# A change to a kernel

A Trainium2 kernel in Tile for eight cores. Each change is traced through the code before it is run; then its result is given, and at the end why.

## The inputs

From the reference program:

~~~python
D_MODEL = 1024
BATCH = 1
SEQ = 1024
DEPTH = 2
GRID_W = 64
CTX_LEN = 256
MIX_W = D_MODEL
N_MIXERS = 4
BR_W = MIX_W // N_MIXERS
HEAD_DIM = 64
RET_HEADS = BR_W // HEAD_DIM
SG_HEADS = BR_W // HEAD_DIM
GDN_HEADS = BR_W // HEAD_DIM
RET_CHUNK = 128
SG_CHUNK = 128
GDN_CHUNK = 64
CONV_W = 3
ROPE_BASE = 10000.0
EPS = 1e-6
SEGMENTS = (BR_W,) * 15 + (GDN_HEADS,) * 4
IN_W = 15 * BR_W + 4 * GDN_HEADS
kernel_name = 'hybrid_parallel_mixer_dit_block'
flip_time = functools.partial(jnp.flip, axis=1)
_drawn_inputs = setup_float32
def setup_float32(seed: int = 0) -> dict:
    key = jax.random.key(0)
    ks = jax.random.split(key, 18)
    def nrm(k, shape, s):
        return jax.random.normal(k, shape, jnp.float32) * s
    dt = jnp.exp(jax.random.uniform(ks[16], (DEPTH, 2, GDN_HEADS), jnp.float32,
                                    minval=math.log(1e-3), maxval=math.log(1e-1)))
    return {
        'x': nrm(ks[0], (BATCH, SEQ, D_MODEL), 1.0),
        'c': nrm(ks[1], (BATCH, D_MODEL), 1.0),
        'ctx': nrm(ks[2], (BATCH, CTX_LEN, D_MODEL), 1.0),
        'c_ctx': nrm(ks[3], (D_MODEL,), 1.0),
        'w_mod': nrm(ks[4], (DEPTH, D_MODEL, 3 * D_MODEL), 0.5 * D_MODEL ** -0.5),
        'b_mod': nrm(ks[5], (DEPTH, 3 * D_MODEL), 0.02),
        'g_pre': 1.0 + nrm(ks[6], (DEPTH, D_MODEL), 0.02),
        'g_post': 1.0 + nrm(ks[7], (DEPTH, D_MODEL), 0.02),
        'w_in': nrm(ks[8], (DEPTH, D_MODEL, IN_W), D_MODEL ** -0.5),
        'w_out': nrm(ks[9], (DEPTH, MIX_W, D_MODEL), MIX_W ** -0.5),
        'ret_norm_g': 1.0 + nrm(ks[10], (DEPTH, BR_W), 0.02),
        'sg_w': nrm(ks[11], (DEPTH, SG_HEADS, SG_CHUNK, SG_CHUNK), SG_CHUNK ** -0.5),
        'sg_b': 1.0 + nrm(ks[12], (DEPTH, SG_HEADS, SG_CHUNK), 0.1),
        'sc_conv_w': nrm(ks[13], (DEPTH, CONV_W, BR_W), CONV_W ** -0.5),
        'gdn_conv_w': nrm(ks[14], (DEPTH, CONV_W, 3 * BR_W), CONV_W ** -0.5),
        'gdn_a_log': jnp.log(jax.random.uniform(ks[15], (DEPTH, 2, GDN_HEADS), jnp.float32, minval=1.0, maxval=16.0)),
        'gdn_dt_bias': dt + jnp.log(-jnp.expm1(-dt)),
        'gdn_norm_g': 1.0 + nrm(ks[17], (DEPTH, HEAD_DIM), 0.02),
    }
def setup_float32(seed=0):
    import zlib
    import numpy as np
    out = dict(_drawn_inputs(seed))
    spreads = {}
    factors = {'g_pre': 3.583,
     'g_post': 6.805,
     'ret_norm_g': 8.0,
     'sg_b': 4.108,
     'gdn_a_log': 2.736,
     'gdn_norm_g': 8.0}
    for name, (base, spread) in spreads.items():
        noise = np.random.default_rng([zlib.crc32(name.encode()), seed]).standard_normal(out[name].shape)
        drawn = base * np.exp(spread * noise) if base else spread * noise
        out[name] = __import__('jax').numpy.asarray(drawn.astype(out[name].dtype))
    for name, factor in factors.items():
        out[name] = (out[name] * factor).astype(out[name].dtype)
    return out
def setup_inputs():
    return {k: jnp.asarray(v).astype(jnp.bfloat16) for k, v in setup_float32(0).items()}
~~~

## The kernel

This version passes the check below.

~~~python
import numpy as np
import ml_dtypes
from concourse import bass, mybir
ACT = mybir.ActivationFunctionType
OP = mybir.AluOpType
AX = mybir.AxisListType
BF = mybir.dt.bfloat16
F32 = mybir.dt.float32
EPS = 1e-6
GROUP = [list(range(8))]
FQ = 388
CH = 10
LVL = (2, 4, 8, 16)
NBC = 13
def input_shard_spec():
    eight = ("core_a", "core_b", "hbm")
    return {
        "x": (None, eight, None),
        "w_mod": (None, None, eight),
        "b_mod": (None, eight),
    }
def _tables():
    bf = ml_dtypes.bfloat16
    i = np.arange(128)
    A, B = i[:, None], i[None, :]
    cb = np.zeros((8, 128, NBC, 128), np.float32)
    cf = np.zeros((8, 128, 132), np.float32)
    inv = 10000.0 ** (-np.arange(16) / 16.0)
    for p in range(8):
        d, h = p // 4, p % 4
        le = (A <= B) if d == 0 else (A >= B)
        gt = (A > B) if d == 0 else (A < B)
        cb[p, :, 0] = le
        cb[p, :, 1] = gt
        cb[p, :, 2] = np.where(gt, 0, -30000.0)
        cb[p, :, 3] = np.where(le, 0, -30000.0)
        cb[p, :, 4] = np.eye(128)
        lo = lambda s: ((A // (2 * s) == B // (2 * s)) & (A // s % 2 == 1) & (B // s % 2 == 0)).astype(np.float32)
        low = lambda s: lo(s) if d == 0 else lo(s).T
        cb[p, :, 5] = -low(1)
        cb[p, :, 6] = -low(1).T
        for n, s in enumerate(LVL):
            cb[p, :, 7 + n] = -low(s).T
        cb[p, :, 11] = -(A // 32 != B // 32).astype(np.float32)
        gam = 1.0 - 2.0 ** (-5.0 - h)
        df = (B - A) if d == 0 else (A - B)
        cb[p, :, 12] = np.where(le, gam ** np.maximum(df, 0).astype(np.float64), 0) * 0.125
        t = p * 128 + i
        for half, pos in ((0, t // 64), (1, t % 64)):
            ang = pos[:, None] * inv
            cf[p, :, half * 32 : half * 32 + 16] = np.cos(ang)
            cf[p, :, half * 32 + 16 : half * 32 + 32] = np.cos(ang)
            cf[p, :, 64 + half * 32 : 64 + half * 32 + 16] = -np.sin(ang)
            cf[p, :, 64 + half * 32 + 16 : 64 + half * 32 + 32] = np.sin(ang)
        cf[p, :, 128] = gam ** (127.0 - i if d == 0 else i) * 0.125
        cf[p, :, 129] = gam ** (i + 1.0 if d == 0 else 128.0 - i)
        cf[p, :, 130] = gam**128
    sel = np.zeros((4, 2, 128), np.float32)
    for t in range(2):
        for f in range(128):
            sel[2 * t + f // 64, t, f] = 1
    return cb.astype(bf), cf, sel.astype(bf)
def kernel(tc, ins, outs):
    nc = tc.nc
    out = outs[0]
    cbn, cfn, seln = _tables()
    cb_d = nc.inline_tensor(cbn.reshape(8 * 128, NBC * 128), name="cbtab")
    cf_d = nc.inline_tensor(cfn.reshape(8 * 128, 132), name="cftab")
    sel_d = nc.inline_tensor(seln.reshape(4, 256), name="seltab")
    pid = nc.partition_id()
    pool_cm = tc.sbuf_pool(name="sb", bufs=1)
    wk_cm = tc.sbuf_pool(name="wk", bufs=2)
    psA_cm = tc.psum_pool(name="psA", bufs=5)
    psB_cm = tc.psum_pool(name="psB", bufs=3)
    with pool_cm as P, wk_cm as W2, psA_cm as PA, psB_cm as PB:
        uid = [0]
        def sb(shape, dt=BF, tag=None, pool=None):
            uid[0] += 1
            n = tag or f"t{uid[0]}"
            return (pool or P).tile(list(shape), dt, name=f"{n}_{uid[0]}", tag=n)
        def psa(shape, dt=F32):
            uid[0] += 1
            return PA.tile(list(shape), dt, name=f"pa{uid[0]}", tag="pa")
        def psb(shape, dt=F32):
            uid[0] += 1
            return PB.tile(list(shape), dt, name=f"pb{uid[0]}", tag="pb")
        tog = [0]
        def evac(o, i):
            tog[0] ^= 1
            if tog[0]:
                nc.vector.tensor_copy(out=o, in_=i)
            else:
                nc.scalar.copy(out=o, in_=i)
        def mm(o, l, r, s, e):
            nc.tensor.matmul(o, lhsT=l, rhs=r, start=s, stop=e, skip_group_check=True)
        V, S, GP = nc.vector, nc.scalar, nc.gpsimd
        def tt(o, a, b, op, eng=None):
            (eng or V).tensor_tensor(out=o, in0=a, in1=b, op=op)
        def rsq(o, i, add):
            V.tensor_scalar(out=o, in0=i, scalar1=add, scalar2=None, op0=OP.add)
            GP.tensor_tensor(out=o, in0=o, in1=mhalf[0 : o.shape[0], 0:1].to_broadcast(list(o.shape)), op=OP.pow)
        mhalf = sb([128, 1], F32)
        V.memset(mhalf[:], -0.5)
        x_tm = sb([128, 1024], tag="X")
        nc.sync.dma_start(out=x_tm[:], in_=ins["x"][0])
        c_tm = sb([32, 1024], tag="XTt")
        for c in range(2):
            nc.sync.dma_start(out=c_tm[c * 16 : c * 16 + 16, :], in_=ins["ctx"][0][bass.ds(pid * 16 + c * 128, 16), :])
        cb = sb([128, NBC, 128])
        nc.sync.dma_start(out=cb[:].rearrange("p a b -> p (a b)"), in_=cb_d[bass.ds(pid * 128, 128), :])
        cf = sb([128, 132], F32)
        nc.sync.dma_start(out=cf[:], in_=cf_d[bass.ds(pid * 128, 128), :])
        sel = sb([4, 2, 128])
        nc.scalar.dma_start(out=sel[:].rearrange("p a b -> p (a b)"), in_=sel_d[:, :])
        pv = sb([128, 128])
        V.memset(pv[:], 0.0)
        LR = 47
        for l in range(2):
            r = l * LR
            q = nc.scalar
            q.dma_start(out=pv[r : r + 8, :], in_=ins["g_pre"][l].rearrange("(a b) -> a b", b=128))
            q.dma_start(out=pv[r + 8 : r + 16, :], in_=ins["g_post"][l].rearrange("(a b) -> a b", b=128))
            q.dma_start(out=pv[r + 16 : r + 18, :], in_=ins["ret_norm_g"][l].rearrange("(a b) -> a b", b=128))
            q.dma_start(out=pv[r + 18 : r + 24, :], in_=ins["sc_conv_w"][l].rearrange("w (a b) -> (w a) b", b=128))
            q.dma_start(out=pv[r + 24 : r + 42, :], in_=ins["gdn_conv_w"][l].rearrange("w (a b) -> (w a) b", b=128))
            for j in range(2):
                q.dma_start(out=pv[r + 42 : r + 43, j * 64 : j * 64 + 64], in_=ins["gdn_norm_g"][l : l + 1, :])
            q.dma_start(out=pv[r + 43 : r + 46, :], in_=ins["b_mod"][l].rearrange("(a b) -> a b", b=128))
        nc.scalar.dma_start(out=pv[94:102, :], in_=ins["c"][0].rearrange("(a b) -> a b", b=128))
        nc.scalar.dma_start(out=pv[102:110, :], in_=ins["c_ctx"].rearrange("(a b) -> a b", b=128))
        bc = sb([128, 4, 8])
        nc.scalar.dma_start(
            out=bc[:, 0:2, :],
            in_=ins["gdn_a_log"].rearrange("l d h -> (l d h)").unsqueeze(0).to_broadcast([128, 16]).rearrange("p (l f) -> p l f", l=2),
        )
        nc.scalar.dma_start(
            out=bc[:, 2:4, :],
            in_=ins["gdn_dt_bias"].rearrange("l d h -> (l d h)").unsqueeze(0).to_broadcast([128, 16]).rearrange("p (l f) -> p l f", l=2),
        )
        sgb = sb([4, 2, 128])
        nc.scalar.dma_start(out=sgb[:], in_=ins["sg_b"].rearrange("l h i -> h l i"))
        wm = [None, None]
        wmv = ins["w_mod"].rearrange("l (k p) c -> l p k c", p=128)
        win = ins["w_in"].rearrange("l (k p) c -> l p k c", p=128)
        wov = ins["w_out"].rearrange("l (k p) c -> l p k c", p=128)
        for l in range(2):
            wm[l] = sb([128, 8, 384], tag=("LM", "QKT")[l])
        wA, wB, wC, wO, sgw = [None] * 2, [None] * 2, [None] * 2, [None] * 2, [None] * 2
        def load_w(l):
            wA[l] = sb([128, 8, 768], tag="wA")
            wB[l] = sb([128, 8, 1040], tag="wB")
            wC[l] = sb([128, 8, 2048], tag="wC")
            wO[l] = sb([128, 8, 1024], tag="wO")
            sgw[l] = sb([128, 4, 128], tag="sgw")
            for k in range(0, 8, 4):
                nc.sync.dma_start(out=wA[l][:, k : k + 4], in_=win[l][:, k : k + 4, 0:768])
            for k in range(0, 8, 2):
                nc.sync.dma_start(out=wB[l][:, k : k + 2], in_=win[l][:, k : k + 2, 2816:3856])
            nc.sync.dma_start(out=sgw[l][:], in_=ins["sg_w"][l].rearrange("h i j -> i h j"))
            for k in range(0, 8):
                nc.sync.dma_start(out=wC[l][:, k], in_=win[l][:, k, 768:2816])
            for k in range(0, 8, 2):
                nc.sync.dma_start(out=wO[l][:, k : k + 2], in_=wov[l][:, k : k + 2])
        ID = cb[:, 4]
        ones = sb([128, 128])
        V.memset(ones[:], 1.0)
        pvT_p = psa([128, 128], BF)
        nc.tensor.transpose(pvT_p[:], pv[:], ID)
        PV = sb([128, 128], F32)
        V.tensor_copy(out=PV[:], in_=pvT_p[:])
        cT = sb([128, 16])
        S.activation(out=cT[:], in_=PV[:, 94:110], func=ACT.Silu)
        cTv = cT[:].rearrange("p (v k) -> p k v", v=2)
        GS, SH, GG = [None] * 2, [None] * 2, [None] * 2
        def modulation(l):
            nc.sync.dma_start(out=wm[l][:], in_=wmv[l])
            md = psa([128, 3, 2])
            for j in range(3):
                for k in range(8):
                    mm(md[:, j, :], wm[l][:, k, j * 128 : j * 128 + 128], cTv[:, k, :], k == 0, k == 7)
            ms = sb([128, 3, 2], F32)
            tt(ms[:], md[:], PV[:, l * LR + 43 : l * LR + 46].unsqueeze(2).to_broadcast([128, 3, 2]), OP.add)
            ma = sb([128, 8, 6], F32)
            with tc.collective(replica_groups=GROUP, shared_outs=[ma[:]], sems=1) as cc:
                (r,) = cc.sems
                inc = cc.remote_dma_broadcast_einops(ma[:], ms[:].rearrange("p j v -> p (j v)"), remote_sem=r, repeat="R p f -> S p R f")
                cc.wait_inc(r, inc, acquire=[ma[:]])
            mo = sb([128, 2, 24], F32)
            for v in range(2):
                V.tensor_copy(
                    out=mo[:, v, :].rearrange("p (r j) -> p r j", j=3), in_=ma[:].rearrange("p r (j v) -> p r j v", v=2)[:, :, :, v]
                )
            gs = sb([128, 2, 8], F32)
            gg = sb([128, 2, 8], F32)
            gp = PV[:, l * LR : l * LR + 8].unsqueeze(1).to_broadcast([128, 2, 8])
            gq = PV[:, l * LR + 8 : l * LR + 16].unsqueeze(1).to_broadcast([128, 2, 8])
            V.tensor_scalar(out=gs[:], in0=mo[:, :, 8:16], scalar1=1.0, scalar2=32.0, op0=OP.add, op1=OP.mult)
            tt(gs[:], gs[:], gp, OP.mult)
            V.tensor_scalar(out=gg[:], in0=mo[:, :, 16:24], scalar1=32.0, scalar2=None, op0=OP.mult)
            tt(gg[:], gg[:], gq, OP.mult)
            GS[l], SH[l], GG[l] = gs, mo, gg
        modulation(0)
        load_w(0)
        XT = sb([128, 8, 160], F32)
        xp = psa([128, 8, 128], BF)
        for k in range(8):
            nc.tensor.transpose(xp[:, k, :], x_tm[:, k * 128 : k * 128 + 128], ID)
        V.tensor_copy(out=XT[:, :, 0:128], in_=xp[:])
        xp2 = psa([128, 8, 32], BF)
        for k in range(8):
            nc.tensor.transpose(xp2[:, k, :], c_tm[:, k * 128 : k * 128 + 128], ID[0:32, 0:32])
        S.copy(out=XT[:, :, 128:160], in_=xp2[:])
        modulation(1)
        hE = sb([128, 10, 8, 6])
        GP.memset(hE[:], 0.0)
        Wn = sb([128, CH, 128])
        GP.memset(Wn[:], 0.0)
        S2 = sb([128, CH, 128])
        GP.memset(S2[:], 0.0)
        Sc = sb([128, CH + 1, 64])
        GP.memset(Sc[:], 0.0)
        cC = sb([128, CH], F32)
        V.tensor_copy(out=cC[0:64, :], in_=cf[0:64, 130:131].to_broadcast([64, CH]))
        AB = sb([128, 8, FQ])
        OB = sb([128, 8, 128])
        OC = sb([128, 2, 128])
        def layer(l):
            last = l == 1
            NT = 128 if last else 160
            pr = l * LR
            gs, mo, gg = GS[l], SH[l], GG[l]
            dg = sb([128, 24, 128], tag="dg")
            for n in range(24):
                GP.tensor_scalar(out=dg[:, n, :], in0=ID, scalar1=PV[:, pr + 18 + n : pr + 19 + n], scalar2=None, op0=OP.mult)
            nea = sb([128, 8], F32, tag="nea")
            S.activation(out=nea[:], in_=bc[:, l, :], func=ACT.Exp)
            V.tensor_scalar(out=nea[:], in0=nea[:], scalar1=-1.0, scalar2=None, op0=OP.mult)
            sq = sb([128, 8, 160], tag="PR")
            S.activation(out=sq[:], in_=XT[:], func=ACT.Square)
            ssp = psa([128, 160])
            for k in range(8):
                mm(ssp[:], ones[:], sq[:, k, :], k == 0, k == 7)
            rst = sb([128, 160], F32, tag="rst")
            rsq(rst[:], ssp[:], 1024.0 * EPS)
            xn = sb([128, 8, 160], F32, tag="G2")
            tt(xn[:], XT[:], rst[:].unsqueeze(1).to_broadcast([128, 8, 160]), OP.mult)
            hT = sb([128, 8, 166], tag="hT")
            for k in range(8):
                V.tensor_scalar(
                    out=hT[:, k, 1:129], in0=xn[:, k, 0:128], scalar1=gs[:, 0, k : k + 1], scalar2=mo[:, 0, k : k + 1], op0=OP.mult, op1=OP.add
                )
                S.activation(
                    out=hT[:, k, 130:166].rearrange("p (c t) -> p c t", c=2)[:, :, 1:17],
                    in_=xn[:, k, 128:160].rearrange("p (c t) -> p c t", c=2),
                    func=ACT.Identity,
                    scale=gs[:, 1, k : k + 1],
                    bias=mo[:, 1, k : k + 1],
                )
            ed = sb([128, 8, 6], tag="ed")
            hc = hT[:, :, 130:166].rearrange("p k (c t) -> p k c t", c=2)
            edc = ed[:, :, 2:6].rearrange("p k (c t) -> p k c t", c=2)
            GP.tensor_copy(out=ed[:, :, 0:1], in_=hT[:, :, 1:2])
            GP.tensor_copy(out=ed[:, :, 1:2], in_=hT[:, :, 128:129])
            GP.tensor_copy(out=edc[:, :, :, 0], in_=hc[:, :, :, 1])
            GP.tensor_copy(out=edc[:, :, :, 1], in_=hc[:, :, :, 16])
            with tc.collective(replica_groups=GROUP, shared_outs=[hE[:, 1:9]], sems=1) as cc:
                (r,) = cc.sems
                inc = cc.remote_dma_broadcast_einops(hE[:, 1:9], ed[:], remote_sem=r, repeat="R p k t -> S p R k t")
                cc.wait_inc(r, inc, acquire=[hE[:, 1:9]])
            lo = hE[:, bass.ds(pid, 1)]
            hi = hE[:, bass.ds(pid + 2, 1)]
            V.tensor_copy(out=hT[:, :, 0:1], in_=lo[:, 0, :, 1:2])
            V.tensor_copy(out=hc[:, :, :, 0], in_=lo[:, 0, :, 2:6].rearrange("p k (c t) -> p k c t", c=2)[:, :, :, 1])
            V.tensor_copy(out=hT[:, :, 129:130], in_=hi[:, 0, :, 0:1])
            V.tensor_copy(out=hc[:, :, :, 17], in_=hi[:, 0, :, 2:6].rearrange("p k (c t) -> p k c t", c=2)[:, :, :, 0])
            hl = lambda k: hT[:, k, 1:129]
            hx = sb([128, 8, 32], tag="hx")
            GP.tensor_copy(out=hx[:].rearrange("p k (c t) -> p k c t", c=2), in_=hc[:, :, :, 1:17])
            AC = sb([32, 8, FQ], tag="G2")
            rq = psa([128, 512])
            for k in range(8):
                mm(rq[:], hl(k), wA[l][:, k, 0:512], k == 0, k == 7)
            rv = psa([128, 256])
            for k in range(8):
                mm(rv[:], hl(k), wA[l][:, k, 512:768], k == 0, k == 7)
            ABf = AB[:, 0:4, 0:256].rearrange("p h (a f) -> p a h f", a=2)
            rqv = rq[:].rearrange("p (g f) -> p g f", f=64)
            ra = sb([128, 8, 64], F32, tag="PR")
            rb = sb([128, 8, 64], F32, tag="PG")
            tt(ra[:], rqv, cf[:, 0:64].unsqueeze(1).to_broadcast([128, 8, 64]), OP.mult)
            rq4 = rq[:].rearrange("p (g a b f) -> p g a b f", a=2, b=2, f=16)
            rb4 = rb[:].rearrange("p g (a b f) -> p g a b f", a=2, b=2)
            sn = cf[:, 64:128].rearrange("p (a b f) -> p a b f", a=2, b=2)
            for b in range(2):
                tt(
                    rb4[:, :, :, b, :],
                    rq4[:, :, :, 1 - b, :],
                    sn[:, :, b, :].unsqueeze(1).to_broadcast([128, 8, 2, 16]),
                    OP.mult,
                )
            for a in range(2):
                tt(
                    AB[:, 0:4, a * 128 : a * 128 + 64],
                    ra[:, a * 4 : a * 4 + 4, :],
                    rb[:, a * 4 : a * 4 + 4, :],
                    OP.add,
                    GP,
                )
            S.copy(out=AB[:, 0:4, 256:320], in_=rv[:].rearrange("p (h f) -> p h f", f=64))
            cq = psa([32, 512])
            for k in range(8):
                mm(cq[:], hx[:, k], wA[l][:, k, 0:512], k == 0, k == 7)
            cv = psa([32, 256])
            for k in range(8):
                mm(cv[:], hx[:, k], wA[l][:, k, 512:768], k == 0, k == 7)
            for a in range(2):
                S.copy(out=AC[:, 0:4, a * 128 : a * 128 + 64], in_=cq[:, a * 256 : a * 256 + 256].rearrange("p (h f) -> p h f", f=64))
            S.copy(out=AC[:, 0:4, 256:320], in_=cv[:].rearrange("p (h f) -> p h f", f=64))
            for n, (np_, lh, dst) in enumerate(((128, hl, AB), (32, lambda k: hx[:, k], AC))):
                ap = psa([np_, 16])
                for k in range(8):
                    mm(ap[:], lh(k), wB[l][:, k, 1024:1040], k == 0, k == 7)
                xa = sb([np_, 8], F32, tag=f"xa{n}")
                tt(xa[:], ap[:, 0:8], bc[0:np_, 2 + l, :], OP.add)
                nx = sb([np_, 8], F32, tag=f"nx{n}")
                V.scalar_tensor_tensor(out=nx[:], in0=xa[:], scalar=-1.0, in1=xa[:], op0=OP.mult, op1=OP.min)
                S.activation(out=nx[:], in_=nx[:], func=ACT.Exp)
                S.activation(out=nx[:], in_=nx[:], func=ACT.Ln, bias=1.0)
                V.scalar_tensor_tensor(out=xa[:], in0=xa[:], scalar=0.0, in1=nx[:], op0=OP.max, op1=OP.add)
                tt(xa[:], xa[:], nea[0:np_, :], OP.mult)
                V.tensor_copy(out=dst[:, :, 384], in_=xa[:])
                tt(dst[:, :, 385], xa[:], dst[:, :, 384], OP.subtract)
                th = sb([np_, 8], F32, tag=f"th{n}")
                S.activation(out=th[:], in_=ap[:, 8:16], func=ACT.Tanh, scale=0.5)
                V.tensor_scalar(out=th[:], in0=th[:], scalar1=0.5, scalar2=0.5, op0=OP.mult, op1=OP.add)
                V.tensor_copy(out=dst[:, :, 386], in_=th[:])
                tt(dst[:, :, 387], th[:], dst[:, :, 386], OP.subtract)
            pg = sb([128, 6, 166], tag="E")
            for g in range(2):
                gp_ = psa([128, 3, 166])
                for t in range(3):
                    for k in range(8):
                        mm(gp_[:, t, :], wB[l][:, k, (g * 3 + t) * 128 : (g * 3 + t) * 128 + 128], hT[:, k, :], k == 0, k == 7)
                evac(pg[:, g * 3 : g * 3 + 3, :], gp_[:])
            sg6 = sb([128, 6, 166], tag="ET")
            for g in range(2):
                cp = psa([128, 3, 164])
                for t in range(3):
                    for i in range(3):
                        mm(cp[:, t, :], dg[:, 6 + i * 6 + g * 3 + t, :], pg[:, g * 3 + t, i : i + 164], i == 0, i == 2)
                th = sb([128, 3, 164], F32, tag="X")
                S.activation(out=th[:], in_=cp[:], func=ACT.Tanh, scale=0.5)
                V.scalar_tensor_tensor(out=sg6[:, g * 3 : g * 3 + 3, 0:164], in0=th[:], scalar=1.0, in1=cp[:], op0=OP.add, op1=OP.mult)
            sgc = sb([128, 6, 32], tag="sgc")
            GP.tensor_copy(
                out=sgc[:].rearrange("p g (c t) -> p g c t", c=2),
                in_=sg6[:, :, 130:166].rearrange("p g (c t) -> p g c t", c=2)[:, :, :, 0:16],
            )
            for n, (np_, dst) in enumerate(((128, AB), (32, AC))):
                tm = psa([np_, 768], BF)
                for t in range(6):
                    if n == 0:
                        src = sg6[:, t, 0:128]
                    else:
                        src = sgc[:, t, :]
                    nc.tensor.transpose(tm[:, t * 128 : t * 128 + 128], src, ID)
                s2 = sb([np_, 8, 64], F32, tag=("LT", "o21")[n])
                S.activation(out=s2[:].rearrange("p a b -> p (a b)"), in_=tm[:, 0:512], func=ACT.Square)
                ss = sb([np_, 8], F32, tag=f"ss{n}")
                V.tensor_reduce(out=ss[:], in_=s2[:], axis=AX.X, op=OP.add)
                rsq(ss[:], ss[:], 4.0 * EPS)
                V.tensor_scalar(out=ss[:, 0:4], in0=ss[:, 0:4], scalar1=0.125, scalar2=None, op0=OP.mult)
                for a in range(2):
                    tt(
                        dst[:, 0:4, a * 128 + 64 : a * 128 + 128],
                        tm[:, a * 256 : a * 256 + 256].rearrange("p (h f) -> p h f", f=64),
                        ss[:, a * 4 : a * 4 + 4].unsqueeze(2).to_broadcast([np_, 4, 64]),
                        OP.mult,
                    )
                S.mul(out=dst[:, 0:4, 320:384], in_=tm[:, 512:768].rearrange("p (h f) -> p h f", f=64), mul=0.5)
                V.tensor_copy(out=dst[:, 4:8, 0:384], in_=dst[:, 0:4, 0:384])
            RB = sb([128, CH, FQ], tag="RB")
            with tc.collective(replica_groups=GROUP, shared_outs=[RB[:]], sems=2) as cc:
                r1, r2 = cc.sems
                i1 = cc.remote_dma_broadcast_einops(RB[:, 2:10], AB[:], remote_sem=r1, rearrange="R p S f -> S p R f")
                i2 = cc.remote_dma_broadcast_einops(
                    RB[:, 0:2], AC[:], remote_sem=r2, rearrange="R (c p) S f -> S (R p) c f", sizes={"c": 2}
                )
                cc.wait_inc(r1, i1, acquire=[RB[:, 2:10]])
                cc.wait_inc(r2, i2, acquire=[RB[:, 0:2]])
            ghl = sb([128, 2, CH], tag="ghl")
            V.tensor_copy(out=ghl[:], in_=RB[:, :, 384:386].rearrange("p c n -> p n c"))
            be_ = sb([128, CH], F32, tag="be")
            tt(be_[:], RB[:, :, 386], RB[:, :, 387], OP.add)
            be = be_[:]
            G2 = sb([128, 2, CH, 128], tag="G2")
            for n in range(2):
                tt(
                    G2[:, n],
                    ghl[:, n].unsqueeze(2).to_broadcast([128, CH, 128]),
                    cb[:, 1].unsqueeze(1).to_broadcast([128, CH, 128]),
                    OP.mult,
                    V if n == 0 else GP,
                )
            cp = psa([128, 3, CH])
            for n, lh in enumerate((cb[:, 0], cb[:, 1], ones[:])):
                for q in range(2):
                    mm(cp[:, n, :], lh, ghl[:, q], q == 0, q == 1)
            eg = sb([128, 3, CH], F32, tag="eg")
            S.activation(out=eg[:], in_=cp[:], func=ACT.Exp)
            V.tensor_copy(out=cC[64:128, :], in_=eg[64:128, 2, :])
            bg = sb([128, CH], F32, tag="bg")
            tt(bg[:], be, eg[:, 0], OP.mult)
            QS = sb([128, CH, 128], tag="QS")
            KT = sb([128, CH, 128], tag="KT")
            VB = sb([128, CH, 128], tag="VB")
            bcol = lambda a: a.unsqueeze(2).to_broadcast([128, CH, 64])
            V.tensor_scalar(out=QS[:, :, 0:64], in0=RB[:, :, 0:64], scalar1=cf[:, 129:130], scalar2=None, op0=OP.mult)
            tt(QS[:, :, 64:128], RB[:, :, 64:128], bcol(eg[:, 0]), OP.mult, GP)
            V.tensor_scalar(out=KT[:, :, 0:64], in0=RB[:, :, 128:192], scalar1=cf[:, 128:129], scalar2=None, op0=OP.mult)
            tt(KT[:, :, 64:128], RB[:, :, 192:256], bcol(eg[:, 1]), OP.mult, GP)
            tt(VB[:, :, 0:64], RB[:, :, 320:384], bcol(be), OP.mult)
            tt(VB[:, :, 64:128], RB[:, :, 192:256], bcol(bg[:]), OP.mult)
            QKT = sb([128, CH, 3, 128], tag="QKT")
            for c in range(0, CH, 2):
                tp = psa([128, 2, 3, 128], BF)
                for j in range(2):
                    for n, src in enumerate((RB[:, c + j, 0:128], RB[:, c + j, 128:256], QS[:, c + j, :])):
                        nc.tensor.transpose(tp[:, j, n, :], src, ID)
                evac(QKT[:, c : c + 2], tp[:])
            E = sb([128, CH, 128], tag="E")
            ET = sb([128, CH, 128], tag="ET")
            L = sb([128, CH, 128], tag="L")
            LT = sb([128, CH, 128], tag="LT")
            PR = sb([128, CH, 128], tag="PR")
            PG = sb([128, CH, 128], tag="PG")
            LM = sb([128, 4, CH, 128], tag="LM")
            LO = sb([128, CH, 128], tag="LO")
            X = sb([128, CH, 128], tag="X")
            XTt = sb([128, CH, 128], tag="XTt")
            U = sb([128, CH, 128], tag="QS")
            NN = sb([128, CH, 128], tag="ET")
            s0 = sb([128, CH, 128], tag="E")
            UW = sb([128, CH, 128], tag="L")
            batches = [(0, 4), (4, 7), (7, 10)]
            kg = lambda c: QKT[64:128, c, 1, :]
            for a, b in batches:
                nb = b - a
                bb = lambda m: cb[:, m].unsqueeze(1).to_broadcast([128, nb, 128])
                sl = slice(a, b)
                pe = psa([128, nb, 128])
                mm(pe[:], cb[:, 0], G2[:, 0, sl], True, False)
                mm(pe[:], cb[:, 0], G2[:, 1, sl], False, False)
                mm(pe[:], ID, bb(2), False, True)
                S.activation(out=E[:, sl], in_=pe[:], func=ACT.Exp)
                tt(E[:, sl], E[:, sl], be[:, sl].unsqueeze(2).to_broadcast([128, nb, 128]), OP.mult, GP)
                pt = psa([128, nb, 128])
                mm(pt[:], ID, bb(3), True, False)
                for c in range(a, b):
                    mm(pt[:, c - a], G2[:, 0, c], cb[:, 0], False, False)
                    mm(pt[:, c - a], G2[:, 1, c], cb[:, 0], False, True)
                S.activation(out=ET[:, sl], in_=pt[:], func=ACT.Exp)
                kk = psa([128, nb, 128])
                for c in range(a, b):
                    mm(kk[:, c - a], kg(c), kg(c), True, True)
                tt(L[:, sl], kk[:], E[:, sl], OP.mult)
                lp = psa([128, nb, 128], BF)
                for c in range(a, b):
                    nc.tensor.transpose(lp[:, c - a], L[:, c], ID)
                S.copy(out=LT[:, sl], in_=lp[:])
                p1 = psa([128, nb, 128])
                for c in range(a, b):
                    mm(p1[:, c - a], QKT[0:64, c, 1, :], QKT[0:64, c, 0, :], True, True)
                tt(PR[:, sl], p1[:], bb(12), OP.mult)
                p2 = psa([128, nb, 128])
                for c in range(a, b):
                    mm(p2[:, c - a], kg(c), QKT[64:128, c, 0, :], True, True)
                tt(PG[:, sl], p2[:], ET[:, sl], OP.mult)
                tt(X[:, sl], L[:, sl], bb(5), OP.mult)
                tt(X[:, sl], X[:, sl], bb(4), OP.add)
                tt(XTt[:, sl], LT[:, sl], bb(6), OP.mult)
                tt(XTt[:, sl], XTt[:, sl], bb(4), OP.add)
                for n in range(4):
                    tt(LM[:, n, sl], LT[:, sl], bb(7 + n), OP.mult, GP)
                tt(LO[:, sl], L[:, sl], bb(11), OP.mult, GP)
            for n in range(4):
                for a, b in batches:
                    nb = b - a
                    sl = slice(a, b)
                    pu = psa([128, nb, 128])
                    mm(pu[:], ID, cb[:, 4].unsqueeze(1).to_broadcast([128, nb, 128]), True, False)
                    for c in range(a, b):
                        mm(pu[:, c - a], LM[:, n, c], X[:, c], False, True)
                    evac(U[:, sl], pu[:])
                for a, b in batches:
                    nb = b - a
                    sl = slice(a, b)
                    if n < 3:
                        px = psa([128, nb, 128])
                        for c in range(a, b):
                            mm(px[:, c - a], XTt[:, c], U[:, c], True, True)
                        evac(X[:, sl], px[:])
                    px = psa([128, nb, 128])
                    for c in range(a, b):
                        mm(px[:, c - a], U[:, c], XTt[:, c], True, True)
                    evac(XTt[:, sl], px[:])
            for a, b in batches:
                nb = b - a
                sl = slice(a, b)
                ps = psa([128, nb, 128])
                for c in range(a, b):
                    mm(ps[:, c - a], XTt[:, c], VB[:, c], True, True)
                evac(s0[:, sl], ps[:])
                ps = psa([128, nb, 128])
                for c in range(a, b):
                    mm(ps[:, c - a], LO[:, c], XTt[:, c], True, True)
                evac(NN[:, sl], ps[:])
            for it in range(3):
                for a, b in batches:
                    sl = slice(a, b)
                    src = s0 if it == 0 else UW
                    ps = psa([128, b - a, 128])
                    mm(ps[:], ID, s0[:, sl], True, False)
                    for c in range(a, b):
                        mm(ps[:, c - a], NN[:, c], src[:, c], False, True)
                    evac(UW[:, sl], ps[:])
            for a, b in ((0, 5), (5, 10)):
                ps = psa([128, b - a, 64])
                for c in range(a, b):
                    mm(ps[64:128, c - a, :], UW[:, c, 64:128], KT[:, c, 64:128], True, True)
                V.tensor_scalar(out=Wn[64:128, a:b, 64:128], in0=ps[64:128], scalar1=-1.0, scalar2=None, op0=OP.mult)
            for a, b in batches:
                ps = psa([128, b - a, 128])
                for c in range(a, b):
                    mm(ps[64:128, c - a, :], UW[:, c, 64:128], PG[:, c], True, True)
                V.scalar_tensor_tensor(
                    out=QKT[64:128, a:b, 2, :], in0=ps[64:128], scalar=-1.0, in1=QKT[64:128, a:b, 2, :], op0=OP.mult, op1=OP.add
                )
            BB = sb([128, CH, 64], tag="BB")
            for a, b in ((0, 5), (5, 10)):
                ps = psa([128, b - a, 64])
                for c in range(a, b):
                    mm(ps[0:64, c - a, :], KT[:, c, 0:64], RB[:, c, 256:320], True, True)
                    mm(ps[64:128, c - a, :], KT[:, c, 64:128], UW[:, c, 0:64], True, True)
                evac(BB[:, a:b], ps[:])
            d = pid // 4
            for n in range(CH):
                m = (1 - 2 * n) if n < 2 else (11 - 2 * n)
                ix = d * m + n
                m2 = (1 - 2 * (n + 1)) if n + 1 < 2 else (11 - 2 * (n + 1))
                ps = psa([128, 64])
                mm(ps[:], ID, BB[:, bass.ds(ix, 1), :], True, False)
                mm(ps[:], Wn[:, bass.ds(ix, 1), :], Sc[:, n], False, True)
                if n < CH - 1:
                    V.scalar_tensor_tensor(
                        out=Sc[:, n + 1, :],
                        in0=Sc[:, n, :],
                        scalar=cC[:, bass.ds(ix, 1)],
                        in1=ps[:],
                        op0=OP.mult,
                        op1=OP.add,
                    )
                GP.tensor_copy(out=S2[0:64, bass.ds(ix, 1), 0:64], in_=Sc[0:64, n : n + 1, :])
                GP.tensor_copy(out=S2[64:128, bass.ds(ix, 1), 64:128], in_=Sc[64:128, n : n + 1, :])
            for a, b in ((0, 2), (2, 6), (6, 10)):
                if last and a == 0:
                    continue
                ps = psa([128, b - a, 128])
                for c in range(a, b):
                    mm(ps[:, c - a, 0:64], PR[:, c], RB[:, c, 256:320], True, False)
                    mm(ps[:, c - a, 64:128], PG[:, c], UW[:, c, 0:64], False, False)
                    mm(ps[:, c - a, :], QKT[:, c, 2, :], S2[:, c], False, True)
                evac(OC[:] if a == 0 else OB[:, a - 2 : b - 2], ps[:])
            OL = sb([128, 8, 128], tag="OL")
            OX = sb([32, 8, 128], tag="OX")
            with tc.collective(replica_groups=GROUP, shared_outs=[OL[:], OX[:]], sems=2) as cc:
                r1, r2 = cc.sems
                i1 = cc.remote_dma_broadcast_einops(OL[:], OB[:], remote_sem=r1, rearrange="R p S f -> S p R f")
                if not last:
                    i2 = cc.remote_dma_broadcast_einops(
                        OX[:], OC[:], remote_sem=r2, rearrange="R (S p) c f -> S (c p) R f", sizes={"c": 2, "S": 8}
                    )
                cc.wait_inc(r1, i1, acquire=[OL[:]])
                if not last:
                    cc.wait_inc(r2, i2, acquire=[OX[:]])
            yT = sb([128, 8, 160], tag="yT")
            hw = hT[:, :, 0:166]
            def fm(cols, n0, w):
                ps = psb([128, len(cols), w])
                for t, (wt, c0) in enumerate(cols):
                    for k in range(8):
                        mm(ps[:, t, :], wt[:, k, c0 : c0 + 128], hw[:, k, n0 : n0 + w], k == 0, k == 7)
                return ps
            def toks(ap):
                return ap[:, :, 1:129], ap[:, :, 130:166].rearrange("p n (c t) -> p n c t", c=2)[:, :, :, 1:17]
            Wd = 130 if last else 166
            z4 = sb([128, 4, 166], tag="z4")
            def silu2(dst, cols):
                ps = fm(cols, 0, Wd)
                th = sb([128, 2, 166], F32, tag="zth", pool=W2)
                S.activation(out=th[:, :, 0:Wd], in_=ps[:], func=ACT.Tanh, scale=0.5)
                V.scalar_tensor_tensor(out=dst, in0=th[:, :, 0:Wd], scalar=1.0, in1=ps[:], op0=OP.add, op1=OP.mult)
            for t in range(2):
                src, off = ((wC[l], 0), (wB[l], 768))[t]
                silu2(z4[:, 2 * t : 2 * t + 2, 0:Wd], [(src, off), (src, off + 128)])
            up = fm([(wC[l], 256), (wC[l], 384)], 0, Wd)
            gu = sb([128, 2, 166], tag="gu")
            S.activation(out=gu[:, :, 0:Wd], in_=up[:], func=ACT.Gelu_apprx_tanh)
            vns = []
            for n, (np_, lh) in enumerate(((128, hl), (32, lambda k: hx[:, k]))):
                if last and n:
                    continue
                vp = psb([np_, 256])
                for k in range(8):
                    mm(vp[:], lh(k), wC[l][:, k, 512:768], k == 0, k == 7)
                gv = sb([np_, 256], F32, tag=f"gv{n}")
                S.activation(out=gv[:], in_=vp[:], func=ACT.Gelu_apprx_tanh)
                st = sb([np_, 6], F32, tag=f"st{n}")
                V.bn_stats(out=st[:], in_=gv[:])
                mv = sb([np_, 2], F32, tag=f"mv{n}")
                V.bn_aggr(out=mv[:], in_=st[:])
                rsq(mv[:, 1:2], mv[:, 1:2], EPS)
                vn = sb([np_, 256], tag=f"vn{n}")
                V.tensor_scalar(out=vn[:], in0=gv[:], scalar1=mv[:, 0:1], scalar2=mv[:, 1:2], op0=OP.subtract, op1=OP.mult)
                vns.append(vn)
            sgT = sb([128, 4, 128], tag="sgT")
            sp = psb([128, 4, 128], BF)
            for h in range(4):
                nc.tensor.transpose(sp[:, h], sgw[l][:, h], ID)
            V.tensor_copy(out=sgT[:], in_=sp[:])
            gz = sb([128, 2, 166], tag="gz")
            silu2(gz[:, :, 0:Wd], [(wC[l], 768), (wC[l], 896)])
            tt(gz[:, :, 0:Wd], gz[:, :, 0:Wd], gu[:, :, 0:Wd], OP.mult, GP)
            gzl, gzc = toks(gz[:])
            sp = psb([128, 2, 128])
            for t in range(2):
                mm(sp[:, t], sel[:, t], sgb[:, l], True, False)
                for j in range(2):
                    h = 2 * t + j
                    mm(sp[j * 64 : j * 64 + 64, t], vns[0][:, h * 64 : h * 64 + 64], sgT[:, h], False, True)
            V.scalar_tensor_tensor(out=yT[:, 2:4, 0:128], in0=sp[:], scalar=0.5, in1=gzl, op0=OP.mult, op1=OP.mult)
            if not last:
                vx = sb([128, 2, 256], tag="vx")
                with tc.collective(replica_groups=GROUP, shared_outs=[vx[:]], sems=1) as cc:
                    (r,) = cc.sems
                    inc = cc.remote_dma_broadcast_einops(vx[:], vns[1][:], remote_sem=r, repeat="R (c p) f -> S (R p) c f", sizes={"c": 2})
                    cc.wait_inc(r, inc, acquire=[vx[:]])
                sgS = sb([128, 4, 16], tag="sgS")
                GP.tensor_copy(out=sgS[:], in_=sgT[:, :, bass.ds(pid * 16, 16)])
                sbS = sb([4, 16], tag="sbS")
                GP.tensor_copy(out=sbS[:], in_=sgb[:, l, bass.ds(pid * 16, 16)])
                sp = psb([128, 2, 2, 16])
                for t in range(2):
                    for c in range(2):
                        mm(sp[:, t, c], sel[:, t], sbS[:], True, False)
                        for j in range(2):
                            h = 2 * t + j
                            mm(sp[j * 64 : j * 64 + 64, t, c], vx[:, c, h * 64 : h * 64 + 64], sgS[:, h], False, True)
                for t in range(2):
                    V.scalar_tensor_tensor(
                        out=yT[:, 2 + t, 128:160].rearrange("p (c t) -> p c t", c=2),
                        in0=sp[:, t], scalar=0.5, in1=gzc[:, t], op0=OP.mult, op1=OP.mult,
                    )
            cps = fm([(wC[l], 1280), (wC[l], 1408)], 0, Wd)
            cs = sb([128, 2, 166], tag="cs")
            S.copy(out=cs[:, :, 0:Wd], in_=cps[:])
            hps = fm([(wC[l], 1536), (wC[l], 1664)], 0, Wd)
            ch = sb([128, 2, 166], tag="ch")
            tt(ch[:, :, 0:Wd], hps[:], cs[:, :, 0:Wd], OP.mult)
            bz = sb([128, 2, 166], tag="bz")
            silu2(bz[:, :, 0:Wd], [(wC[l], 1792), (wC[l], 1920)])
            bps = fm([(wC[l], 1024), (wC[l], 1152)], 0, Wd)
            tt(bz[:, :, 0:Wd], bps[:], bz[:, :, 0:Wd], OP.mult)
            bzl, bzc = toks(bz[:])
            cvp = psb([128, 2, 166])
            for t in range(2):
                for i in range(3):
                    mm(cvp[:, t, 1 : Wd - 1], dg[:, i * 2 + t, :], ch[:, t, i : i + Wd - 2], i == 0, i == 2)
            V.scalar_tensor_tensor(out=yT[:, 4:6, 0:128], in0=cvp[:, :, 1:129], scalar=0.5, in1=bzl, op0=OP.mult, op1=OP.mult)
            if not last:
                for t in range(2):
                    V.scalar_tensor_tensor(
                        out=yT[:, 4 + t, 128:160].rearrange("p (c t) -> p c t", c=2),
                        in0=cvp[:, t, 130:166].rearrange("p (c t) -> p c t", c=2)[:, :, 1:17],
                        scalar=0.5, in1=bzc[:, t], op0=OP.mult, op1=OP.mult,
                    )
            ng = sb([128, 3], F32, tag="ng")
            V.tensor_scalar(out=ng[:, 0:2], in0=PV[:, pr + 16 : pr + 18], scalar1=0.5, scalar2=None, op0=OP.mult)
            V.tensor_scalar(out=ng[:, 2:3], in0=PV[:, pr + 42 : pr + 43], scalar1=0.5, scalar2=None, op0=OP.mult)
            zl, zc = toks(z4[:])
            for n, (np_, src) in enumerate(((128, OL), (32, OX))):
                if last and n:
                    continue
                os_ = sb([np_, 8, 64], F32, tag=("KT", "os1")[n])
                osf = os_[:].rearrange("p g f -> p (g f)")
                tt(osf, src[:, 0:4].rearrange("p h f -> p (h f)"), src[:, 4:8].rearrange("p h f -> p (h f)"), OP.add)
                o2 = sb([np_, 8, 64], F32, tag=("VB", "o21")[n])
                S.activation(out=o2[:].rearrange("p g f -> p (g f)"), in_=osf, func=ACT.Square)
                sm = sb([np_, 8], F32, tag=f"sm{n}")
                V.tensor_reduce(out=sm[:], in_=os_[:], axis=AX.X, op=OP.add)
                sv = sb([np_, 8], F32, tag=f"sv{n}")
                V.tensor_reduce(out=sv[:], in_=o2[:], axis=AX.X, op=OP.add)
                smv = sm[:].rearrange("p (h m) -> p h m", m=2)
                V.memset(smv[:, :, 1], 0.0)
                V.tensor_scalar(out=sm[:], in0=sm[:], scalar1=1.0 / 64, scalar2=None, op0=OP.mult)
                mq = sb([np_, 8], F32, tag=f"mq{n}")
                tt(mq[:], sm[:], sm[:], OP.mult)
                V.scalar_tensor_tensor(out=sv[:], in0=sv[:], scalar=1.0 / 64, in1=mq[:], op0=OP.mult, op1=OP.subtract)
                V.tensor_scalar(out=sv[:], in0=sv[:], scalar1=0.0, scalar2=None, op0=OP.max)
                rsq(sv[:], sv[:], EPS)
                tt(os_[:], os_[:], sm[:].unsqueeze(2).to_broadcast([np_, 8, 64]), OP.subtract)
                yn = sb([np_, 2, 4, 64], tag=f"yn{n}")
                tt(
                    yn[:].rearrange("p m h f -> p h m f"),
                    os_[:].rearrange("p (h m) f -> p h m f", m=2),
                    sv[:].rearrange("p (h m) -> p h m", m=2).unsqueeze(3).to_broadcast([np_, 4, 2, 64]),
                    OP.mult,
                )
                yp = psa([128, 4, np_], BF)
                for m in range(2):
                    for t in range(2):
                        nc.tensor.transpose(yp[:, m * 2 + t, :], yn[:, m, 2 * t : 2 * t + 2, :].rearrange("p h f -> p (h f)"), ID[0:np_, 0:np_])
                for m in range(2):
                    for t in range(2):
                        kt = t if m == 0 else 6 + t
                        gsc = ng[:, t : t + 1] if m == 0 else ng[:, 2:3]
                        if n == 0:
                            V.scalar_tensor_tensor(
                                out=yT[:, kt, 0:128], in0=yp[:, m * 2 + t, :], scalar=gsc, in1=zl[:, 2 * m + t], op0=OP.mult, op1=OP.mult
                            )
                        else:
                            V.scalar_tensor_tensor(
                                out=yT[:, kt, 128:160].rearrange("p (c t) -> p c t", c=2),
                                in0=yp[:, m * 2 + t, :].rearrange("p (c t) -> p c t", c=2),
                                scalar=gsc, in1=zc[:, 2 * m + t], op0=OP.mult, op1=OP.mult,
                            )
            ops = []
            osq = sb([128, 8, 160], tag="PR")
            for f0, f1 in ((0, 3), (3, 6), (6, 8)):
                ps = psa([128, f1 - f0, NT])
                for f in range(f0, f1):
                    for k in range(8):
                        mm(ps[:, f - f0], wO[l][:, k, f * 128 : f * 128 + 128], yT[:, k, 0:NT], k == 0, k == 7)
                S.activation(out=osq[:, f0:f1, 0:NT], in_=ps[:], func=ACT.Square)
                ops.append((f0, f1, ps))
            sp = psa([128, NT])
            for k in range(8):
                mm(sp[:], ones[:], osq[:, k, 0:NT], k == 0, k == 7)
            rp = sb([128, 160], F32, tag="rp")
            rsq(rp[:, 0:NT], sp[:], 1024.0 * EPS)
            on = sb([128, 8, 160], F32, tag="G2")
            for f0, f1, ps in ops:
                tt(on[:, f0:f1, 0:NT], ps[:], rp[:, 0:NT].unsqueeze(1).to_broadcast([128, f1 - f0, NT]), OP.mult)
            for k in range(8):
                V.scalar_tensor_tensor(
                    out=XT[:, k, 0:128], in0=on[:, k, 0:128], scalar=gg[:, 0, k : k + 1], in1=XT[:, k, 0:128], op0=OP.mult, op1=OP.add
                )
                if not last:
                    V.scalar_tensor_tensor(
                        out=XT[:, k, 128:160], in0=on[:, k, 128:160], scalar=gg[:, 1, k : k + 1], in1=XT[:, k, 128:160], op0=OP.mult, op1=OP.add
                    )
        layer(0)
        load_w(1)
        layer(1)
        xb = sb([128, 8, 128], tag="X")
        V.tensor_copy(out=xb[:], in_=XT[:, :, 0:128])
        op_ = psa([128, 8, 128], BF)
        for k in range(8):
            nc.tensor.transpose(op_[:, k], xb[:, k], ID)
        fin = sb([128, 1024], tag="XTt")
        V.tensor_copy(out=fin[:], in_=op_[:].rearrange("p k f -> p (k f)"))
        allo = sb([128, 8, 1024], tag="wC")
        with tc.collective(replica_groups=GROUP, shared_outs=[allo[:]], sems=1) as cc:
            (r,) = cc.sems
            inc = cc.remote_dma_broadcast_einops(allo[:], fin[:], remote_sem=r, repeat="R p f -> S p R f")
            cc.wait_inc(r, inc, acquire=[allo[:]])
        nc.sync.dma_start(out=out[0].rearrange("(r p) f -> p r f", p=128), in_=allo[:])
~~~

## The check

Each version is built for the chip and then run in the instruction-level simulator with its race detector on. The run must end, and the outputs must be finite and agree with the reference within bounds. A version can fail by a data race, a semaphore race, a deadlock, NaN or inf, wrong values, a read of memory that it has not written, or a refusal by the build. The simulator fills memory that was never written with NaN and refuses most reads of bytes that still belong to an earlier tile. Tile gives a tile its slot at its first write; tiles of one tag take their slots in the order in which the code first writes them, while other ready work may be reordered; a deadlock over slots is found when the kernel is built.

## Change 1, to the kernel above

~~~diff
--- before.py
+++ after.py
@@ -6,6 +6,7 @@
 AX = mybir.AxisListType
 BF = mybir.dt.bfloat16
 F32 = mybir.dt.float32
+I32 = mybir.dt.int32
 EPS = 1e-6
 GROUP = [list(range(8))]
 FQ = 388
@@ -97,10 +98,17 @@
         def tt(o, a, b, op, eng=None):
             (eng or V).tensor_tensor(out=o, in0=a, in1=b, op=op)
         def rsq(o, i, add):
-            V.tensor_scalar(out=o, in0=i, scalar1=add, scalar2=None, op0=OP.add)
-            GP.tensor_tensor(out=o, in0=o, in1=mhalf[0 : o.shape[0], 0:1].to_broadcast(list(o.shape)), op=OP.pow)
-        mhalf = sb([128, 1], F32)
-        V.memset(mhalf[:], -0.5)
+            sh = list(o.shape)
+            xx = W2.tile(sh, F32, name=f"rx{uid[0]}", tag=f"rx{sh[1]}")
+            t = W2.tile(sh, F32, name=f"rt{uid[0]}", tag=f"rt{sh[1]}")
+            uid[0] += 1
+            V.tensor_scalar(out=xx[:], in0=i, scalar1=add, scalar2=None, op0=OP.add)
+            V.tensor_scalar(out=t[:].bitcast(I32), in0=xx[:].bitcast(I32), scalar1=1, scalar2=None, op0=OP.arith_shift_right)
+            V.tensor_scalar(out=o.bitcast(I32), in0=t[:].bitcast(I32), scalar1=-1.0, scalar2=float(0x5F3759DF), op0=OP.mult, op1=OP.add)
+            for _ in range(3):
+                tt(t[:], o, o, OP.mult)
+                V.scalar_tensor_tensor(out=t[:], in0=t[:], scalar=-0.5, in1=xx[:], op0=OP.mult, op1=OP.mult)
+                V.scalar_tensor_tensor(out=o, in0=t[:], scalar=1.5, in1=o, op0=OP.add, op1=OP.mult)
         x_tm = sb([128, 1024], tag="X")
         nc.sync.dma_start(out=x_tm[:], in_=ins["x"][0])
         c_tm = sb([32, 1024], tag="XTt")
~~~

### Trace

1. The diff, in order.
   - Hunk 1 adds the name `I32`.
   - Hunk 2 removes `mhalf` ([128,1] F32, pool `sb`) with its memset, and the GpSimd `pow`.
   - It adds two F32 tiles per `rsq` call in `W2` (pool `wk`, `bufs=2`), tags `rx{sh[1]}` and `rt{sh[1]}`.
   - It adds three `tensor_scalar` operations, two of them on int32 views, then three rounds of one `tensor_tensor` and two `scalar_tensor_tensor`, all on VectorE.
   - No semaphore, collective or PSUM tag changes.

2. Is the arithmetic right? `scalar1=1 ... arith_shift_right` acts on the raw bits of `xx`. The Trainium skill's page "DVE: scalar operands, raw-bit mode, write accounting and state across instructions" says shifts pass raw bits and an immediate is a raw 32-bit pattern, so an integer 1 is a shift by one. The next line computes `-1.0 * t + float(0x5F3759DF)` in fp32. For x = 1024 the bits are 0x44800000, and shifted 0x22400000 = 574619648. The constant rounds to 1597463040, and the difference is near 1022843392. Rounding costs at most about a hundred units of a 2^23 mantissa, negligible for a seed. The value stays below 2^31, so the int32 store holds it.

3. Do the rounds converge? `t = o*o`, then `t*-0.5*xx`, then `(t+1.5)*o` is Newton for x^-0.5. A seed error of about 3.4e-2 becomes about 1.7e-3, then 5e-6, then fp32 noise. The smallest x is EPS = 1e-6, since `sv` is clamped at 0 before `rsq` and the other sums are not negative. At that size `o*o` is about 1e6, so nothing overflows. NaN and wrong values are closed here.

4. Does aliasing break a call? `rsq(ss[:], ss[:], 4.0 * EPS)` passes one buffer as `o` and `i`. The first line copies `i + add` into `xx`, and `i` is not read again, so the write through `o.bitcast(I32)` is harmless. The same closes `mv[:, 1:2]` and `sv[:]`. Updates with `out=o, in1=o` overlap exactly and elementwise.

5. Are the operands legal? `ssp[:]` and `sp[:]` are PSUM inputs to one `tensor_scalar` each, the only tensor input there. All later operands are SBUF, F32 or int32 at 4-byte offsets, starting at partition 0, so two-input instructions do not start in different quadrants. `mv[:, 1:2]` starts at byte 4, a multiple of 4. The bitcast keeps the element size, so strides and counts stay.

6. Who writes each new buffer before it is read? `xx` is written first, `t` by the shift before the subtraction reads it, and `o` by the seed before `tt(t[:], o, o, ...)`. Consecutive VectorE operations depend on each other, and the framework emits those waits from tile accesses. `mhalf` has no remaining reader. Names stay distinct because `uid[0] += 1` follows each pair.

7. Can the slots deadlock? Per call one `xx` and one `t` are live, and both die before the next call's tiles have to wait. Two slots per tag suffice.

8. Does SBUF still hold everything? The tags come from `sh[1]`: 160 (`rst`, and `rp` in layer 0), 128 (`rp` in layer 1, `NT` = 128), 8 (`ss`, `sv`), 1 (`mv`). With two slots each, for `rx` plus `rt`, that is 4*640 + 4*512 + 4*32 + 4*32 = 4864 bytes per partition. The base is large, so it is added up, each tag at its largest tile, rounded to 32 bytes.

9. Setup tags:
   - X 2560, XTt 2560, cb 3328, cf 544, sel 512, pv 256, bc 64, sgb 512: 10336.
   - LM 10240, QKT 7680: 28256.
   - wA 12288, wB 16640, wC 32768, wO 16384, sgw 1024: 107360.
   - ones 256, PV 512, cT 32, two modulations at 544: 109248.
   - XT 5120, hE 960, Wn 2560, S2 2560, Sc 1408, cC 64, AB 6208, OB 2048, OC 512: 130688.

10. Layer tags, first half:
   - dg 6144, nea 32, PR 2560, rst 640, G2 6208 (from `AC`), hT 2656, ed 96, hx 512, PG 2560: 152096.
   - xa, nx, th 192, E 2560, ET 2560, sgc 384, LT 2560, o21 2048, ss 64: 162464.
   - RB 7776, ghl, be, eg, bg 320, QS, KT, VB 7680, L and LO 5120, BB 1280: 184640.

11. Layer tags, second half:
   - OL and OX 4096, yT 2560, z4 1344, gu 672, gv 2048, st, mv, vn 1152: 196512.
   - sgT 1024, gz 672, vx 1024, sgS 128, sbS 32, cs, ch, bz 2016, ng 32, os1 2048, sm, sv, mq 192, yn 2048, rp 640: 206368.
   - zth 1344 in two slots, 2688: 209056.

12. Before the change `mhalf` made this 209088. After it the total is 209056 + 4864 = 213920. The Trainium skill's SBUF page gives 224 KiB active less 16 KiB of DMA-descriptor scratch, about 208 KiB, which is 212992. The new total is 928 bytes over. Dropping the 32-byte rounding saves only about 450 bytes and still leaves it over.

13. One thing could rescue it. `rx128` and `rt128` are asked for once each, in layer 1. If the pool reserved one slot for each, 1024 bytes would return and the total would be 212896, just inside. A tag is described as sharing `bufs` slots, so two are counted. The printed lines do not show the pool reserving fewer.

14. Weighing. Arithmetic, aliasing, operands, order and slots all close. What remains is space: the two-slot scratch tags of widths 160 and 128 carry a nearly full SBUF past 208 KiB. That would be met while the kernel is built, before any instruction runs. The forecast is a refusal for lack of space, with doubt resting on the exact limit and on how a once-used tag is counted.

Verdict before the run: the build refuses it (chance of passing: 37 in 100).

### Result

The version was refused by the build.

~~~text
ValueError: Not enough space for pool "wk" with 7.375 kb per partition, max_allocated=0 in MemoryType.SB. There was 6.3125 kb per partition left
Pool allocated at kernel.py:83
~~~

## Trying a fix

Step 12 found this fault. The message's 7.375 kb is all of pool `wk`: 2688 bytes of `zth` and 4864 of scratch; 6.3125 kb is left. A repair must save 1088 bytes. One tag across widths drops the separate 128-wide slots and keeps both buffers.

~~~diff
--- before.py
+++ after.py
@@ -100,6 +100,6 @@
         def rsq(o, i, add):
             sh = list(o.shape)
-            xx = W2.tile(sh, F32, name=f"rx{uid[0]}", tag=f"rx{sh[1]}")
-            t = W2.tile(sh, F32, name=f"rt{uid[0]}", tag=f"rt{sh[1]}")
+            xx = W2.tile(sh, F32, name=f"rx{uid[0]}", tag="rx")
+            t = W2.tile(sh, F32, name=f"rt{uid[0]}", tag="rt")
             uid[0] += 1
             V.tensor_scalar(out=xx[:], in0=i, scalar1=add, scalar2=None, op0=OP.add)
~~~

Tags `rx` and `rt` now take two slots of 640 bytes each, 2560 in all, so `wk` needs 5248 bytes, or 5.125 kb, against 6.3125 kb. The new risk is waiting between calls of different widths, but each call's scratch dies inside that call and no earlier call needs a later one, so no cycle forms. What remains is a fault in the int32 seed, which never ran; steps 2 to 5 make that unlikely. Chance of passing: 87 in 100.

The patched version passed the check.

The pass confirms that the shared tags fit and that the `rsq` arithmetic stays within the check's bounds; the exact limit stays untested, and the patched version was not run on a chip. The patch cures the fault for the check. It gives up the separate slots of widths 8 and 1, so narrow calls now share two slots with wide ones. Merging widths 160 and 128 alone would free 2048 bytes, by the same count.

## Why change 1 failed

The deciding rule is that a tag holds `bufs` slots of its largest tile, so each new width in a tag's name reserves its own slots even when it is used once. It comes from the code and the pool's description; the message gives only the pool's size and the space left. Before the change `wk` held `zth` alone and fitted, and `mhalf` cost only 32 bytes.

On a chip. The build refuses this version, so no program exists and nothing reaches a chip.

The trace in hindsight. The forecast was right, by the real cause. Steps 8 and 12 decided it. The trace's `sb` tags recount to 206368.

Step 12, "The new total is 928 bytes over": the shortage was 1088; the budget that the recount implies is 212832, not 212992, and nothing printed explains the 160 bytes.

Step 13, "212896, just inside": with single slots for `rx128` and `rt128`, `wk` would need 6528 bytes against 6464, still 64 over.

The doubt on counting a once-used tag is settled: the pool reserved two slots for each. The refused build gave the Newton arithmetic of steps 2 and 3 no evidence; the patched version keeps those lines and passed.

To carry over. When a helper gains scratch tiles whose tag is built from a shape, list every width that its callers pass and count each tag at its own full `bufs` (here the pool's), used once or not, against the space left. With a margin of about 1 KiB, do not trust a nominal 208 KiB to the byte.
